# A change to a kernel

A Trainium2 kernel in raw Bass. Each change is traced through the code before it is run; then its result is given, and at the end why.

## The inputs

From the reference program:

~~~python
D_MODEL = 1024
BATCH = 1
SEQ = 512
DEPTH = 2
N_MIXERS = 2
N_RWKV_LAYERS = (DEPTH + 1) // 2
N_ATTN_LAYERS = DEPTH // 2
RWKV_HEAD_SIZE = 64
RWKV_HEADS = D_MODEL // RWKV_HEAD_SIZE
RWKV_DECAY_LORA = max(32, int(round(1.8 * D_MODEL ** 0.5 / 32)) * 32)
RWKV_AAA_LORA = max(32, int(round(1.8 * D_MODEL ** 0.5 / 32)) * 32)
RWKV_MV_LORA = max(32, int(round(1.3 * D_MODEL ** 0.5 / 32)) * 32)
RWKV_GATE_LORA = max(32, int(round(0.6 * D_MODEL ** 0.8 / 32)) * 32)
RWKV_LN_EPS = 64e-5
ATTN_HEAD_DIM = 64
ATTN_HEADS = D_MODEL // ATTN_HEAD_DIM
DILATION_PAIRS = ((128, 1), (512, 4), (2048, 16))
N_GROUPS = len(DILATION_PAIRS)
BAND_BLOCK = max(w // d for w, d in DILATION_PAIRS)
NUM_BUCKETS = 32
MAX_DISTANCE = max(w for w, _ in DILATION_PAIRS)
NEG_INF = -1e30
D_FF = -(-8 * D_MODEL // (3 * 256)) * 256
RMS_EPS = 1e-6
kernel_name = "hybrid_rwkv7_dilated_attn_trunk"
~~~

## The kernel

This version passes the check below. Parts that the changes do not touch are left out, as marked.

~~~python
import math
from contextlib import ExitStack
import numpy as np
import concourse.bass as bass
from concourse import mybir
F32 = mybir.dt.float32
F32R = mybir.dt.float32r
ALU = mybir.AluOpType
ACT = mybir.ActivationFunctionType
P = 128
S = 512
D = 1024
KC = D // P
HD = 64
NHP = D // P
NT = S // P
CH = 64
NCH = S // CH
F = 2816
FC = F // P
# ... lines 21 to 24 left out
RAW = 2
PAN = 3
LEAD = PAN - 1
VECS = ["mix0", "ffn0", "mix1", "ffn1", "mu0", "mu1", "mu2", "mu3", "mu4", "mu5",
        "w0", "a0", "k_k", "k_a", "r_k", "ln_w", "ln_b"]
PAN_K, PAN_V, PAN_R, PAN_WA, PAN_G = 0, 2, 3, 11, 12
# ... lines 31 to 50 stand in the diff
N_LEV = 6
C_HALF = C_LEV + (N_LEV - 1) * CH
C_RESET = C_HALF + CH
C_OH = C_RESET + 512
N_CONST = C_OH + 3 * 384
def shape_constants():
    c = np.zeros((P, N_CONST), np.float32)
    i = np.arange(P)
    same = lambda m: (i[:, None] // m) == (i[None, :] // m)
    c[:, C_ID:C_ID + P] = np.eye(P)
# ... lines 61 to 63 left out
    row, col = (i % CH)[:, None], np.arange(CH)[None, :]
# ... lines 65 to 77 left out
    for g in range(3):
# ... lines 79 to 89 left out
        at = C_OH + g * 384
# ... lines 91 to 98 left out
O_RAW = 0
O_WHI = O_RAW + RAW * 1024
O_WLO = O_WHI + PAN * 1024
O_CON = O_WLO + PAN * 1024
O_PV = O_CON + 512
N_PV = len(VECS) * KC + 6 + 5
O_SM = O_PV + 160
O_RSTD = O_SM + 96
O_X = O_RSTD + S
O_A = O_X + KC * S
O_B = O_A + 2 * KC * S
# ... lines 110 to 163 left out
O_FT = O_A + 6 * S
O_XG = O_B
# ... lines 166 to 175 left out
assert O_DW + S <= O_B
# ... lines 177 to 180 left out
O_PT = O_A
O_QH, O_QL, O_HEADR = O_A + 4 * S, O_A + 5 * S, TOTAL - P
N_PT = 4
# ... lines 184 to 190 stand in the diff
            for at, end in zip(cuts, cuts[1:]):
                with ExitStack() as placed:
                    if at:
                        placed.enter_context(nc.sbuf_tensor(f"before_{name}{at}", [P, at], dtype))
                    seen.append((at, end, placed.enter_context(nc.sbuf_tensor(f"{name}{at}", [P, end - at], dtype))))
            return seen
        def window(seen, off, n, lo, hi):
            for at, end, tensor in seen:
                if at <= off < end:
                    return tensor[lo:hi, off - at:off - at + n]
        as_f32, as_f32r = windows(F32, "f", F_CUTS), windows(F32R, "r", R_CUTS)
        ctx.enter_context(nc.sbuf_tensor("whole_map", [P, TOTAL], F32))
        banks = [ctx.enter_context(nc.psum_tensor(f"bank{i}", [P, 512], F32)) for i in range(8)]
# ... lines 204 to 210 left out
        def f(off, n=S, lo=0, hi=P):
            return window(as_f32, off, n, lo, hi)
        def r(off, n=S, lo=0, hi=P):
            return window(as_f32r, off, n, lo, hi)
        def rf(off, n=S, lo=0, hi=P):
            return r(off, n, lo, hi).bitcast(F32)
        def con(c, n=P, lo=0, hi=P):
            return f(O_CON + c, n, lo, hi)
        def vec(name, k, lo=0, hi=P):
            return f(O_PV + VECS.index(name) * KC + k, 1, lo, hi)
        def kol(c, lo=0, hi=P):
            return f(O_PV + c, 1, lo, hi)
        def xk(k):
            return f(O_X + k * S)
# ... lines 225 to 242 left out
        def proj_of_key(hp):
            return 2 * hp - 3
        def proj_of_value(hp):
            return 2 * hp - 2
        T_WO0 = PAN_PROJ
        T_IN0 = T_WO0 + KC
        T_OUT0 = T_IN0 + 2 * FC
        T_QKV = T_OUT0 + KC
        T_WO1 = T_QKV + 9 * NHP
# ... lines 252 to 267 stand in the diff
        SIDE = {0: [("w", 1), ("kk", 1), ("b_tr", 0), ("bonus", 1), ("akv", 0), ("mean", -1), ("var", -1),
                    ("first", 1), ("bsc", 1), ("ksc", 1), ("g", -1)],
                1: [("a", 1), ("v_tr", 0), ("a_tr", 0), ("k_tr", 0), ("akv", 0), ("first", 1), ("bsc", 1), ("ksc", 1)]}
        SIDE_TURN = {b: {use: n for n, use in enumerate(each_iteration(SIDE[b]))} for b in SIDE}
        def side_read(eng, b, name, hp):
            eng.wait_ge(s[f"bank{b}_free"], SIDE_TURN[b][name, hp] + 1)
        def projected(eng):
            for b in range(2):
                eng.wait_ge(s[f"tile_free{b}"], (T_WO0 + 1 - b) // 2)
# ... lines 277 to 283 left out
        def att_step(b, name, hp):
# ... lines 285 to 290 left out
            base = lambda it: 8 + 10 * (it - 1) if it else 0
            if name == "lse":
                return base(hp + 1) + (8 if hp < NHP - 1 else 1)
            if name == 8:
                return base(hp + 1)
            return base(hp) + (name + 1 + (name == 7) if hp else name)
        def att_read(eng, b, name, hp):
            eng.wait_ge(s[f"bank{b}_free"], att_turn(b, name, hp) + 1)
        NORM_ACC = [O_TMP + 2 * S] + [x + 5 * S for x in NORM_TMP]
        def p_of(t):
# ... lines 301 to 307 stand in the diff
                return PAN_QKV + t - T_QKV
            return PAN_OUT1 + (FC * (t - T_OUT1 + 1) - 1) // 8
        def full(eng, t):
            eng.wait_ge(s["dense"], TILE_AT[t])
        def freed(t):
            return s[f"tile_free{t % 2}"]
        block = ctx.enter_context(nc.Block())
        @block.sync
        def _(sp):
            for k in range(KC):
                sp.dma_start(hk(k), xT[k * P:(k + 1) * P, :]).then_inc(s[f"x_in{k}"], 16)
                if k == 0:
                    sp.dma_start(con(C_ONES), const[:, C_ONES:C_ONES + P]).then_inc(s["ones_in"], 16)
                if k == 1:
                    sp.dma_start(f(O_PV, N_PV), pvec).then_inc(s["vec_in"], 16)
            def panel(p):
                if p >= RAW and is_split(p - RAW):
                    sp.wait_ge(s["w_lo"], split_of(p - RAW) + 1)
                elif p >= RAW:
                    sp.wait_ge(s["dense"], PANEL_AT[p - RAW])
                sp.dma_start(f(O_RAW + p % RAW * 1024, 1024), stream[p]).then_inc(s[f"w_raw{p % RAW}"], 16)
            for p in range(PAN_PROJ + RAW):
                panel(p)
                if p == 1:
                    sp.dma_start(f(O_OH, 3 * 384, 0, 33), const[0:33, C_OH:C_OH + 3 * 384]).then_inc(s["oh_in"], 16)
                    sp.dma_start(f(O_REL, 48, 0, 33), rel33).then_inc(s["oh_in"], 16)
                    sp.dma_start(con(C_ID), const[:, C_ID:C_ID + P]).then_inc(s["con_in"], 16)
                    sp.dma_start(con(C_HEAD, 2 * P), const[:, C_HEAD:C_HEAD + 2 * P]).then_inc(s["con_in"], 16)
            full(sp, T_WO0 - 1)
            sp.dma_start(f(O_CM, N_CM), const[:, C_SCORE:C_OH]).then_inc(s["mask_in"], 16)
            def gate_weights(hp):
                if hp >= 2:
                    sp.wait_ge(s["a_ps"], hp - 1)
                sp.dma_start(f(O_LWA + hp % 2 * 2 * P, 2 * P).rearrange("p (l n) -> p l n", l=2),
                             lora_out[:, 0:2, hp * P:(hp + 1) * P]).then_inc(s[f"lwa_in{hp % 2}"], 16)
            def output_gate_weights(hp):
                if hp >= 2:
                    sp.wait_ge(s["g_ps"], hp - 1)
                sp.dma_start(f(O_LWG + hp % 2 * 2 * P, 2 * P).rearrange("p (l n) -> p l n", l=2),
                             lora_out[:, 2:4, hp * P:(hp + 1) * P]).then_inc(s[f"lwg_in{hp % 2}"], 16)
# ... lines 348 to 351 left out
            sp.wait_ge(s["bias_dma"], 48)
            for g in range(3):
                rows = bias_rows[g * 16 * 384:(g + 1) * 16 * 384]
                copies = bias_copies[g * 16 * P * 384:(g + 1) * 16 * P * 384]
                sp.dma_start(copies.rearrange("(h i u) -> h i u", h=16, i=P),
                             bass.AP(tensor=rows.tensor, offset=g * 16 * 384, ap=[[384, 16], [0, P], [1, 384]]))\
                    .then_inc(s["bias_rep"], 16)
            for k in range(-1, NHP - 1):
                if k + 3 < NHP:
                    gate_weights(k + 3)
                for p in (PAN_PROJ + 2 * (k + 2), PAN_PROJ + 2 * (k + 2) + 1):
                    if p < PAN_WO0 + RAW:
                        panel(p)
                if k >= 1:
                    output_gate_weights(k + 1)
# ... lines 367 to 372 stand in the diff
                if 0 <= hp < NHP and i in (7, 8):
                    h = i - 7
                    if hp == 0 and h == 0:
                        sp.wait_ge(s["bias_rep"], 48)
                        sp.wait_ge(s["hd_lo"], FC)
                        full(sp, T_QKV - 1)
                    if hp:
                        att_read(sp, 2 + h, (h, 3), hp - 1)
                    for g, at, width in ((0, 0, 2 * P), (1, 2 * P, P), (2, 3 * P, P)):
                        src = bass.AP(tensor=bias_copies.tensor, offset=(g * 16 + 2 * hp + h) * P * 384 + P - 1,
                                      ap=[[383, P], [1, width]])
                        sp.dma_start(f(O_BIAS + h * S + at, width), src).then_inc(s[f"bias_in{h}"], 16)
            out_k = out.rearrange("(k p) t -> k p t", p=P)
            for m in range(KC):
                sp.wait_ge(freed(T_OUT1 + m), (T_OUT1 + m) // 2 + 1)
                sp.dma_start(out_k[m], xk(m)).then_inc(s["out_done"], 16)
            sp.wait_ge(s["out_done"], 16 * KC)
        @block.tensor
        def _(pe):
            def mm(out, lhsT, rhs, start=True, stop=True):
                return nc.tensor.matmul(out, lhsT, rhs, start=start, stop=stop, skip_group_check=True)
# ... lines 394 to 402 stand in the diff
                    if j == 0 or col == 0:
                        pe.wait_ge(s["w_lo"], q + 1)
                    if gate:
                        pe.wait_ge(s[gate], gate0 + j + 1)
                    w_hi = r(O_WHI + q % PAN * 1024 + col * P, P)
                    w_lo = r(O_WLO + q % PAN * 1024 + col * P, P)
                    mm(bank[:, :], w_hi, rhs_hi(j), j == 0, False)
                    mm(bank[:, :], w_hi, rhs_lo(j), False, False)
                    last = mm(bank[:, :], w_lo, rhs_hi(j), False, j == chunks - 1)
                    if col == 7 or j == chunks - 1:
                        last.then_inc(s["dense"], 1)
            def norm_sum(n):
                pe.wait_ge(s["sq_sum"], KC * n)
                pe.wait_ge(s["ln_norm"], n)
                mm(NORM_SUM[:, :], con(C_ONES), f(NORM_ACC[n])).then_inc(s["norm_ps"], 1)
# ... lines 418 to 421 left out
            def raw(p, c):
                return f(O_RAW + p % RAW * 1024 + c * P, P)
            def plain(t, mixed, gate):
                if t >= 2:
                    pe.wait_ge(freed(t), t // 2)
                pe.wait_ge(s[f"w_raw{t % RAW}"], 16 * (t // RAW + 1))
# ... lines 428 to 430 left out
                last.then_inc(s["dense"], 1)
            def decay_and_gate(t):
                pe.wait_ge(freed(t), t // 2)
                pe.wait_ge(s[f"w_raw{t % RAW}"], 16 * (t // RAW + 1))
# ... lines 435 to 440 left out
                last.then_inc(s["dense"], 1)
# ... lines 442 to 448 left out
            for t in range(PAN_R, PAN_WA):
                product(t, 8 * t, lambda c: mix_hi(0, c), lambda c: mix_lo(0, c), KC,
                        "mix_lo" if t == PAN_R else None)
            decay_and_gate(PAN_WA)
# ... lines 453 to 459 stand in the diff
                p = PAN_PROJ + n
                if c == 0:
                    pe.wait_ge(s[f"w_raw{p % RAW}"], 16 * (p // RAW + 1))
                    if n:
                        pe.wait_ge(s["proj_sb"], n)
                mixed = O_MIXK if n % 2 else O_MIXV
                last = mm(banks[6][:, :], raw(p, c), f(mixed + c * S), c == 0, c == KC - 1)
                if c == KC - 1:
                    last.then_inc(s["dense"], 1)
            def fill(b, name, hp):
                if SIDE_TURN[b][name, hp]:
                    pe.wait_ge(s[f"bank{b}_free"], SIDE_TURN[b][name, hp])
# ... lines 472 to 490 left out
            def value_flip(hp):
                fill(1, "v_tr", hp)
                if hp:
                    pe.wait_ge(s["proj_sb"], proj_of_value(hp) + 1)
# ... lines 495 to 652 left out
            def walk(hp, c):
# ... lines 654 to 662 left out
                at = P + (c - 1) * CH if c < NCH - 1 else 0
# ... lines 664 to 686 left out
            for k in range(-1, NHP + 1):
# ... lines 688 to 761 left out
                if after:
                    k_scores(k + 1)
                project(k, 14)
# ... lines 765 to 780 stand in the diff
                            lambda c: r(O_HD + (FC + c) * S), FC, "hd_lo" if m == 0 else None, FC * n)
            feed_forward(0, T_IN0, PAN_IN0, T_OUT0, PAN_OUT0)
            def qkv(hp, g, kind):
                return O_QN + (hp % 2 * 6 + g * 2 + kind) * S
            def fill_att(b, name, hp):
                if att_turn(b, name, hp):
                    pe.wait_ge(s[f"bank{b}_free"], att_turn(b, name, hp))
            def projection_aux(hp, i):
                g, kind = divmod(i, 3)
# ... lines 790 to 797 left out
                else:
                    pe.wait_ge(freed(T_QKV + 9 * hp + i), (T_QKV + 9 * hp + i) // 2 + 1)
# ... lines 800 to 897 left out
            feed_forward(1, T_IN1, PAN_IN1, T_OUT1, PAN_OUT1)
        @block.scalar
        def _(act):
# ... lines 901 to 903 left out
                nc.scalar.preload_act_table_set("natural_log_exp_and_others")
            def split_high(panel):
                while ahead[0] < N_SPLIT and panel_of(ahead[0]) <= panel:
# ... lines 907 to 913 stand in the diff
                    ahead[0] += 1
            def rsqrt_norm(n):
                if n:
# ... lines 917 to 920 left out
                A(f(O_RSTD), NORM_SUM[:, :], ACT.Ln, bias=kol(K_EPS), scale=1.0 / D).then_inc(s["ln_norm"], 1)
                act.wait_ge(s["ln_norm"], n + 1)
                A(f(O_RSTD), f(O_RSTD), ACT.Exp, scale=-0.5).then_inc(s["rstd"], 1)
            def round_mixed(i):
                act.wait_ge(s["mix_t"], i + 1)
                A(mix_hi(*divmod(i, KC)), f(O_TMP + i % N_TMP * S), ACT.Copy).then_inc(s["mix_hi"], 1)
# ... lines 927 to 934 left out
            for k in range(KC):
# ... lines 936 to 938 left out
                A(f(O_XX + k * S), hk(k), ACT.Identity, scale=f(O_SM + 48 + k, 1)).then_inc(s["h_part"], 1)
            def take(t, off, func=ACT.Copy):
                full(act, t)
                A(f(off), banks[t % 2][:, :], func).then_inc(freed(t), 1)
            take(PAN_K, O_KIN)
            take(PAN_K + 1, O_KIN + S)
            for g in range(3):
                act.wait_ge(s["bias_ps"], g + 1)
                A(f(O_E + g * 384, 384, 0, 16), banks[2 + g][0:16, 0:384], ACT.Copy).then_inc(s["bias_sb"], 1)
# ... lines 948 to 961 left out
            for t in range(PAN_R, PAN_PROJ):
# ... lines 963 to 965 left out
                if t == PAN_WA:
                    full(act, t)
                    A(f(O_TW, S, 0, LORA), banks[t % 2][0:LORA, :], ACT.Tanh)
                    A(f(O_TA, S, LORA, P), banks[t % 2][LORA:P, :], ACT.Copy).then_inc(freed(t), 1)
                else:
                    take(t, *OUT[t])
            def side(b, ready, out, func=ACT.Copy, in_=None, **kw):
                act.wait_ge(*ready)
                return A(out, banks[b][:, :] if in_ is None else in_, func, **kw).then_inc(s[f"bank{b}_free"], 1)
            def half(off, e, n=S):
                return f(off, n, CH * e, CH * (e + 1))
            def key_squares(hp):
                if hp:
                    act.wait_ge(s["bonus_ps"], hp)
                if hp >= 2:
                    act.wait_ge(s["proj_sb"], proj_of_key(hp) + 1)
                A(f(O_Q1), kin(hp), ACT.Square, scale=vec("k_k", hp)).then_inc(s["kk_sq"], 1)
# ... lines 983 to 988 left out
            def key_norm(hp):
                side_read(act, 0, "kk", hp)
                A(f(O_RN), f(O_RN), ACT.Ln, scale=65536.0).then_inc(s["kk_ln"], 1)
                act.wait_ge(s["kk_ln"], hp + 1)
                A(f(O_RN), f(O_RN), ACT.Exp, scale=-0.5, bias=kol(K_KKB)).then_inc(s["kk_rs"], 1)
            def decays(hp):
                act.wait_ge(s["cc"], hp + 1)
                if hp:
                    act.wait_ge(s["ar_a"], hp)
                    act.wait_ge(s["scale"], hp)
# ... lines 999 to 1003 left out
                A(bc(f(O_SM, NCH), (1, NCH), (1, 1)), mid, ACT.Exp, scale=-KAPPA).then_inc(s["ep"], 1)
            def decays_back(hp):
                if hp:
                    act.wait_ge(s["bt"], hp)
                A(f(O_EM), f(O_CC), ACT.Exp, scale=KAPPA).then_inc(s["em"], 1)
# ... lines 1009 to 1022 left out
            def keep_inverse(hp, n):
                act.wait_ge(s["u_ps"], (N_LEV - 1) * hp + n)
                lo, hi = (0, P) if n < N_LEV - 1 else (0, CH)
                A(f(O_TU + hp % 2 * 2 * S, S, lo, hi), banks[4][lo:hi, :], ACT.Copy).then_inc(s["u0_sb"], 1)
            def keep_solution(hp):
                act.wait_ge(s["z_ps"], hp + 1)
                for e in range(2):
                    A(half(O_PQ + S, e), banks[4 + e][CH * e:CH * (e + 1), :], ACT.Copy).then_inc(s["z1_sb"], 1)
# ... lines 1031 to 1042 left out
            def keep_readout(hp):
                act.wait_ge(s["ry_ps"], hp + 1)
                for e in (1, 0):
                    if e == 0:
                        act.wait_ge(s["r2_sb"], 2 * hp + 1)
                    A(bc(f(O_Y + e * CH, S - e * CH), (P, NT), (1, CH)),
                      banks[4 + e][:, 4 * CH:8 * CH].rearrange("p (q i) -> p q i", q=NT), ACT.Copy)\
                        .then_inc(s["y0_sb"], 1)
# ... lines 1051 to 1053 left out
            def deviation(hp):
# ... lines 1055 to 1058 left out
                A(f(O_RS), f(O_RS), ACT.Exp, scale=-0.5).then_inc(s["y_rs"], 1)
            def keep_projected_key(hp):
                n = proj_of_key(hp)
                act.wait_ge(s["dense"], PANEL_AT[PAN_PROJ + n])
                act.wait_ge(s["kk"], hp - 1)
                act.wait_ge(s["kp"], hp - 1)
                A(kin(hp), banks[6][:, :], ACT.Copy).then_inc(s["proj_sb"], 1)
            def keep_projected_value(hp):
                n = proj_of_value(hp)
                act.wait_ge(s["dense"], PANEL_AT[PAN_PROJ + n])
                if hp >= 2:
# ... lines 1070 to 1079 stand in the diff
            for k in range(-1, NHP + 1):
                here, after, before = 0 <= k < NHP, k + 1 < NHP, k >= 1
                if after:
# ... lines 1083 to 1113 left out
                if before:
                    deviation(k - 1)
                if here:
# ... lines 1117 to 1133 stand in the diff
                split_high(p_of(t0 + KC) + LEAD)
                rsqrt_norm(n + 1)
            def feed_forward(n, t_in, t_out):
                for i in range(FC):
                    split_high(p_of(t_in + 2 * i) + LEAD)
                    act.wait_ge(freed(t_in + 2 * i), (t_in + 2 * i) // 2 + 1)
                    A(f(O_FT + (2 + i % 2) * S), f(O_FT + i % 2 * S), ACT.Silu).then_inc(s["silu"], 1)
                    split_high(p_of(t_in + 2 * i + 1) + LEAD)
                    act.wait_ge(s["hd"], FC * n + i + 1)
                    A(r(O_HD + i * S), f(O_FT + (6 + i % 2) * S), ACT.Copy).then_inc(s["hd_hi"], 1)
            residual(0, T_WO0)
            feed_forward(0, T_IN0, T_OUT0)
            residual(1, T_OUT0)
            def free(ins, b):
                ins.then_inc(s[f"bank{b}_free"], 1)
            def squares(hp, i):
                g, kind = divmod(i, 3)
                if kind < 2:
                    n, t = 6 * hp + 2 * g + kind, T_QKV + 9 * hp + i
                    act.wait_ge(freed(t), t // 2 + 1)
# ... lines 1154 to 1159 left out
                    A(r(O_QH), f(O_QQ), ACT.Copy).then_inc(s["q_sq_hi"], 1)
            def projection_aux(hp, i):
                g, kind = divmod(i, 3)
                act.wait_ge(s["aux_ps"], 9 * hp + i + 1)
                if kind < 2:
# ... lines 1165 to 1169 left out
                    A(f(O_QS), f(O_QS), ACT.Exp, scale=-0.5).then_inc(s["q_rs"], 1)
# ... lines 1171 to 1191 left out
            def combine(hp):
                att_read(act, 7, None, hp)
                A(r(O_O + hp * S), f(O_DF), ACT.Copy).then_inc(s["att_hi"], 1)
            A(r(O_HEADR, P), con(C_HEAD), ACT.Copy).then_inc(s["head_r"], 1)
# ... lines 1196 to 1234 left out
        def _(dve):
            V = nc.vector
            TT, STT, TS = V.tensor_tensor, V.scalar_tensor_tensor, V.tensor_scalar
            ahead = [0]
            def split_low(panel):
                while ahead[0] < N_SPLIT and panel_of(ahead[0]) <= panel:
                    q = ahead[0]
                    dve.wait_ge(s["w_hi"], q + 1)
                    TT(r(O_WLO + q % PAN * 1024, 1024), f(O_RAW + panel_of(q) % RAW * 1024, 1024),
                       rf(O_WHI + q % PAN * 1024, 1024), ALU.subtract).then_inc(s["w_lo"], 1)
                    ahead[0] += 1
# ... lines 1246 to 1325 left out
            def bonus_terms(hp):
                dve.wait_ge(s["kp"], hp + 1)
                dve.wait_ge(s["kk_ps"], hp + 1)
                STT(f(O_Q1), f(O_A + hp * S), vec("r_k", hp), f(O_KS), ALU.mult, ALU.mult).then_inc(s["rk"], 1)
            def scale_at(hp):
                return O_SM + (8, 16, 32)[hp % 3]
            def chunk_scales(hp):
                dve.wait_ge(s["ep"], hp + 1)
                TT(f(scale_at(hp), NCH - 1).rearrange("p (c o) -> p c o", o=1),
                   bc(f(O_EP + CH, NCH * (CH + 1) - CH), (CH + 1, NCH - 1), (1, 1)),
                   f(O_SM + 1, NCH - 1).rearrange("p (c o) -> p c o", o=1), ALU.mult).then_inc(s["scale"], 1)
            def bonus(hp):
# ... lines 1338 to 1340 left out
                if hp:
                    dve.wait_ge(s["proj_sb"], proj_of_value(hp) + 1)
# ... lines 1343 to 1355 left out
            def x_masked(hp, n):
                dve.wait_ge(s["x_ps"], (N_LEV - 1) * hp + n)
                for e in range(2):
                    lev = half(O_CM + C_LEV - C_SCORE + (n - 1) * CH, e, CH)
                    TT(bc(half(O_XI, e), (CH, 8), (1, CH)),
                       banks[2 + e][CH * e:CH * (e + 1), :].rearrange("p (t j) -> p t j", t=8),
                       bc(lev, (0, 8), (1, CH)), ALU.mult).then_inc(s["x_sb"], 1)
# ... lines 1363 to 1383 left out
            def readout(hp):
                dve.wait_ge(s["ry_ps"], hp + 1)
                for e in range(2):
                    if e:
                        dve.wait_ge(s["y0_sb"], 2 * hp + 1)
                    ar = f(O_AR + hp % 2 * 2 * S + P + e * CH, 2 * S - P - e * CH)
                    TT(bc(f(O_R2 + e * CH, S - e * CH), (P, NT), (1, CH)),
                       banks[4 + e][:, 0:4 * CH].rearrange("p (q i) -> p q i", q=NT),
                       bc(ar, (2 * P, NT), (1, CH)), ALU.add).then_inc(s["r2_sb"], 1)
            def walk(hp, c):
                dve.wait_ge(s["s_ps"], 6 * hp + c)
                STT(f(O_HB + c * P, P), banks[7][:, 0:P], f(scale_at(hp) + c, 1),
                    f(O_HB + c * P, P), ALU.mult, ALU.add).then_inc(s["s_sb"], 1)
            def add_states(hp):
                dve.wait_ge(s["y_ps"], hp + 1)
                dve.wait_ge(s["y0_sb"], 2 * (hp + 1))
                n = S - P
                TT(f(O_Y + CH, n), f(O_Y + CH, n), banks[7][:, P:S], ALU.add)
                TT(f(O_Y + CH + n, CH), f(O_Y + CH + n, CH), banks[7][:, 0:CH], ALU.add).then_inc(s["y_sb"], 1)
            def centre(hp):
                dve.wait_ge(s["mean_ps"], hp + 1)
                if hp:
                    side_read(dve, 0, "g", hp - 1)
                free(TT(f(O_YC), f(O_Y), banks[0][:, :], ALU.subtract), 0)
            def gated(hp):
                dve.wait_ge(s["fin"], hp + 1)
# ... lines 1410 to 1415 stand in the diff
                .then_inc(s["one_ka"], 1)
            dve.wait_ge(s["zeroed"], 2)
            for k in range(-1, NHP + 1):
# ... lines 1419 to 1434 left out
                    walk(k - 1, 3)
                if here:
# ... lines 1437 to 1442 stand in the diff
                    x_masked(k, 3)
                if before:
                    walk(k - 1, 5)
                if after:
                    bonus_terms(k + 1)
                if here:
# ... lines 1449 to 1454 stand in the diff
                    x_masked(k, 4)
                if before:
# ... lines 1457 to 1461 left out
                if before:
                    centre(k - 1)
# ... lines 1464 to 1500 stand in the diff
                split_low(p_of(t0 + KC) + LEAD)
            def feed_forward(n, t_in, t_out):
                def low(i):
                    dve.wait_ge(s["hd_hi"], FC * n + i + 1)
                    TT(r(O_HD + (FC + i) * S), f(O_FT + (6 + i % 2) * S), rf(O_HD + i * S), ALU.subtract)\
                        .then_inc(s["hd_lo"], 1)
                dve.wait_ge(s["rstd"], 2 * n + 2)
                for i in range(FC):
# ... lines 1509 to 1515 stand in the diff
                    TT(f(O_FT + (4 + i % 2) * S), banks[(t + 1) % 2][:, :], f(O_RSTD), ALU.mult)\
                        .then_inc(freed(t + 1), 1)
                    if i:
                        low(i - 1)
                    dve.wait_ge(s["silu"], c)
                    dve.wait_ge(freed(t + 1), (t + 1) // 2 + 1)
# ... lines 1522 to 1528 stand in the diff
            def att_free(ins, b):
                ins.then_inc(s[f"bank{b}_free"], 1)
            def take_projection(hp, i):
                g, kind = divmod(i, 3)
                t = T_QKV + 9 * hp + i
                full(dve, t)
# ... lines 1535 to 1547 left out
                TT(out, in0, in1, ALU.mult).then_inc(freed(t), 1)
            def by_residue(off):
                return bc(f(off), (1, P), (P, 4))
            def norm_projection(hp, i):
                g, kind = divmod(i, 3)
                if kind < 2:
# ... lines 1554 to 1558 left out
                    gain = f(O_SM + 90 + g, 1) if kind == 0 else kol(len(VECS) * KC + 3 + g)
                    if g:
                        STT(by_residue(to), bc(f(O_QR + n % 2 * S), (4, P), (1, 4)), gain,
                            bc(f(O_QS), (4, P), (1, 4)), ALU.mult, ALU.mult).then_inc(s["qk_norm"], 1)
# ... lines 1563 to 1580 left out
            def negate_max(hp, h, half):
                sm = O_SM + 40 * h + 4 * half
                att_read(dve, 2 + h, (h, 2 * half + 1), hp)
                TS(f(sm + 8, 4), f(sm, 4), -1.0, None, ALU.mult).then_inc(s[f"neg_max{h}"], 1)
            def normalize(hp, h, half):
# ... lines 1586 to 1590 left out
                if half:
                    TT(f(sm + 32, 4), f(sm + 8, 4), f(sm + 32, 4), ALU.subtract).then_inc(s[f"lse{h}"], 1)
                else:
                    TT(f(sm + 32, 4), f(sm, 4), f(sm + 32, 4), ALU.add).then_inc(s[f"lse{h}"], 1)
                dve.wait_ge(s["inv_sum"], inv)
                for n in range(4):
                    first = P if n == half == 0 else 0
                    tile = f(O_P + h * 4 * S + (4 * half + n) * 2 * P + first, 2 * P - first)
                    TS(tile, tile, f(sm + 24 + n, 1), None, ALU.mult).then_inc(s[f"probs{h}"], 1)
            def combine(hp):
# ... lines 1601 to 1604 left out
                TT(pr(O_DF), pr(O_OA), ob, ALU.subtract).then_inc(s["o_step"], 1)
                dve.wait_ge(s["o_step"], 2 * hp + 1)
                att_read(dve, 4, "lse", hp)
                TT(f(O_DF), f(O_DF), f(O_DW), ALU.mult).then_inc(s["o_step"], 1)
# ... lines 1609 to 1645 left out
            for m in range(KC):
# ... lines 1647 to 1649 left out
                TT(xk(m), banks[t % 2][:, :], xk(m), ALU.add).then_inc(freed(t), 1)
        @block.gpsimd
        def _(pool):
            TT, TS = nc.gpsimd.tensor_tensor, nc.gpsimd.tensor_scalar
            STT = nc.gpsimd.scalar_tensor_tensor
# ... lines 1655 to 1668 left out
            def gate_key(hp):
# ... lines 1670 to 1672 left out
                TS(f(O_KS), f(O_SA), vec("k_a", hp), f(O_SM + 24 + hp, 1), ALU.mult, ALU.add).then_inc(s["kscale"], 1)
                pool.wait_ge(s["kscale"], hp + 1)
                if hp >= 2:
                    pool.wait_ge(s["proj_sb"], proj_of_key(hp) + 1)
                TT(f(O_KS), f(O_KS), kin(hp), ALU.mult).then_inc(s["kp"], 1)
# ... lines 1678 to 1683 left out
            def scaled_receptance(hp):
# ... lines 1685 to 1687 left out
                TT(ar(hp, 1), by_chunk(O_A + hp * S), ep(1), ALU.mult).then_inc(s["ar_r"], 1)
            def scaled_removal(hp):
                pool.wait_ge(s["kk"], hp + 1)
                TT(ar(hp, 0), by_chunk(O_KK), ep(0), ALU.mult).then_inc(s["ar_a"], 1)
                TT(f(O_SA), f(O_SA), f(O_KK), ALU.mult).then_inc(s["b_vec"], 1)
            def scaled_keys(hp):
# ... lines 1694 to 1698 left out
                TT(f(O_BT + hp % 2 * S), f(O_SA), f(O_EM), ALU.mult).then_inc(s["bt"], 1)
                pool.wait_ge(s["kp"], hp + 1)
                TT(f(O_KT + hp % 2 * S), f(O_KS), f(O_EM), ALU.mult).then_inc(s["kt"], 1)
            def first_units(hp):
                for b in range(2):
                    side_read(pool, b, "first", hp)
                for e in range(2):
                    u = bc(f(O_TU + hp % 2 * 2 * S + e * S), (CH, 8), (1, CH))
                    TT(u, u, bc(unit, (0, 8), (1, CH)), ALU.add).then_inc(s["ui"], 1)
            def b_units(hp):
                for b in range(2):
                    side_read(pool, b, "bsc", hp)
                b = bc(f(O_BU + hp % 2 * 2 * S, 2 * S), (P, 8), (1, CH))
                TT(b, b, bc(unit, (0, 8), (1, CH)), ALU.add).then_inc(s["bi"], 1)
            def finish(hp):
                pool.wait_ge(s["y_rs"], hp + 1)
                side_read(pool, 0, "mean", hp)
                side_read(pool, 0, "bonus", hp)
                TT(f(O_YC), f(O_YC), f(O_RS), ALU.mult).then_inc(s["y_step"], 1)
                pool.wait_ge(s["y_step"], 2 * hp + 1)
# ... lines 1719 to 1727 stand in the diff
                    gate_key(k + 1)
                    centred_decays(k + 1)
                    scaled_receptance(k + 1)
                    scaled_removal(k + 1)
                    scaled_keys(k + 1)
                if before:
                    finish(k - 1)
# ... lines 1735 to 1742 stand in the diff
def kernel(**inputs):
    import concourse.bacc as bacc
    from concourse.bass_utils import run_bass_kernel_spmd as run
    a = {k: np.asarray(v) for k, v in inputs.items()}
    def tiles(w):
        k, m = w.shape
        return w.reshape(k // P, P, m // P, P).transpose(2, 0, 1, 3).reshape(-1, P, P)
    def padded(w, rows, cols):
        out = np.zeros((rows, cols), np.float32)
        out[:w.shape[0], :w.shape[1]] = w
        return out
    w_in = [a["ffn_w_in"][i].reshape(D, 2, FC, P).transpose(0, 2, 1, 3).reshape(D, 2 * F) for i in range(2)]
    qkv = a["attn_w_qkv"][0].reshape(D, 9, NHP, P).transpose(0, 2, 1, 3).reshape(D, 9 * D)
# ... lines 1756 to 1765 stand in the diff
    lora = np.stack([padded(w, P, D) for w in (w2a2, w2a2, g2[:P], g2[P:])], axis=1)
    vecs = [a["mix_norm"][0], a["ffn_norm"][0], a["mix_norm"][1], a["ffn_norm"][1], *a["rwkv_mu"][0],
            a["rwkv_w0"][0], a["rwkv_a0"][0], a["rwkv_k_k"][0], a["rwkv_k_a"][0], a["rwkv_r_k"][0],
            a["rwkv_ln_w"][0], a["rwkv_ln_b"][0]]
    pvec = np.zeros((P, N_PV), np.float32)
    for i, v in enumerate(vecs):
        pvec[:, i * KC:(i + 1) * KC] = v.reshape(KC, P).T
    at = len(vecs) * KC
    for g in range(3):
        pvec[:, at + g] = np.tile(a["attn_q_gain"][0, g], 2)
        pvec[:, at + 3 + g] = np.tile(a["attn_k_gain"][0, g], 2)
# ... lines 1777 to 1783 stand in the diff
    ins = [nc.dram_tensor(k, v.shape, mybir.dt.from_np(v.dtype), kind="ExternalInput").ap() for k, v in arrays.items()]
    out = nc.dram_tensor("outT", (D, S), F32, kind="ExternalOutput").ap()
    trunk(nc, *ins, out)
    got = run(nc, [arrays], core_ids=[0]).results[0]["outT"]
    return np.ascontiguousarray(got.T)[None]
~~~

## The check

Each version is built for the chip and then run in the instruction-level simulator with its race detector on. The run must end, and the outputs must be finite and agree with the reference within bounds. A version can fail by a data race, a semaphore race, a deadlock, NaN or inf, wrong values, a read of memory that it has not written, or a refusal by the build. The simulator fills memory that was never written with NaN and refuses most reads of bytes that still belong to an earlier tile.

## Change 1, to the kernel above

~~~diff
--- before.py
+++ after.py
@@ -31,20 +31,24 @@
 PAN_PROJ = PAN_G + 2
 N_PROJ = 2 * NHP - 3
 PAN_WO0 = PAN_PROJ + N_PROJ
-PAN_IN0 = PAN_WO0 + KC
+EARLY_WO = [(m, c) for m, n in enumerate((5, 5, 5, 6, 6, 7, 7, 7)) for c in range(n)]
+LAST_WO = [(m, c) for m, n in enumerate((5, 5, 5, 6, 6, 7, 7, 7)) for c in range(n, KC)]
+N_EARLY = len(EARLY_WO) // 8
+assert len(EARLY_WO) == 48 and len(LAST_WO) == 16
+PAN_IN0 = PAN_WO0 + N_EARLY
 PAN_OUT0 = PAN_IN0 + 2 * FC
 PAN_QKV = PAN_OUT0 + FC
 PAN_WO1 = PAN_QKV + 9 * NHP
 PAN_IN1 = PAN_WO1 + KC
 PAN_OUT1 = PAN_IN1 + 2 * FC
 N_PAN = PAN_OUT1 + FC
-N_SPLIT = N_PAN - PAN_R - 1 - N_PROJ
+N_SPLIT = N_PAN - PAN_R - 1 - N_PROJ - N_EARLY
 def is_split(p):
-    return PAN_R <= p < PAN_WA or PAN_G <= p < PAN_PROJ or p >= PAN_WO0
+    return PAN_R <= p < PAN_WA or PAN_G <= p < PAN_PROJ or p >= PAN_IN0
 def split_of(p):
-    return p - PAN_R - (p > PAN_WA) - (N_PROJ if p >= PAN_WO0 else 0)
+    return p - PAN_R - (p > PAN_WA) - (N_PROJ + N_EARLY if p >= PAN_IN0 else 0)
 def panel_of(q):
-    return q + PAN_R + (q >= PAN_WA - PAN_R) + (N_PROJ if q >= PAN_PROJ - PAN_R - 1 else 0)
+    return q + PAN_R + (q >= PAN_WA - PAN_R) + (N_PROJ + N_EARLY if q >= PAN_PROJ - PAN_R - 1 else 0)
 C_ID, C_ONES, C_HEAD, C_MEAN = 0, 128, 256, 384
 C_SCORE, C_FIRST = 512, 640
 C_LEV = 768
@@ -184,7 +188,7 @@
 assert O_P + 8 * S <= TOTAL and O_PT + N_PT * S <= O_QR
 F_CUTS = (0, O_A, O_C1, O_EP, O_VTOK, TOTAL)
 R_CUTS = (0, O_A, O_C1, O_HD + 4 * S, O_HD + 37 * S, TOTAL)
-def trunk(nc, xT, stream, lora_out, pvec, const, rel33, out):
+def trunk(nc, xT, stream, wo_last, lora_out, pvec, const, rel33, out):
     with ExitStack() as ctx:
         def windows(dtype, name, cuts):
             seen = []
@@ -252,16 +256,24 @@
         T_IN1 = T_WO1 + KC
         T_OUT1 = T_IN1 + 2 * FC
         TILE_AT, PANEL_AT, steps = [], [], 0
-        for chunks, tiles in ((KC, T_WO0), (KC, -N_PROJ), (KC, KC + 2 * FC), (FC, KC), (KC, T_OUT1 - T_QKV), (FC, KC)):
+        for chunks, tiles in ((KC, T_WO0), (KC, -N_PROJ - N_EARLY), (1, KC), (KC, 2 * FC), (FC, KC),
+                              (KC, T_OUT1 - T_QKV), (FC, KC)):
             for n in range(chunks * abs(tiles)):
                 if n % 8 == 7 or n % chunks == chunks - 1:
                     steps += 1
-                if n % 8 == 7:
+                if n % 8 == 7 and chunks > 1:
                     PANEL_AT.append(steps)
                 if n % chunks == chunks - 1 and tiles > 0:
                     TILE_AT.append(steps)
         assert len(PANEL_AT) == N_PAN
-        YO_AT = {NHP - 2: [0, 1, 2], NHP - 1: [3, 4, 5], NHP: [6, 7]}
+        EARLY_AT = {NHP - 2: 0, NHP - 1: 15, NHP: 31, NHP + 1: 48}
+        LAST_AT = split_of(PAN_IN0 + 2) % PAN * 1024
+        def early_bank(m):
+            return banks[5 if m == 6 else 6]
+        def bank_of(t):
+            if T_WO0 <= t < T_IN0:
+                return banks[2 + (t - T_WO0) % 3]
+            return banks[5 if t == T_IN0 + 2 else t % 2]
         def each_iteration(uses):
             return [(name, k + ahead) for k in range(-1, NHP + 1) for name, ahead in uses
                     if 0 <= k + ahead < NHP]
@@ -301,7 +313,7 @@
             if t < T_WO0:
                 return t
             if t < T_OUT0:
-                return t + N_PROJ
+                return t - T_IN0 + PAN_IN0
             if t < T_QKV:
                 return PAN_OUT0 + (FC * (t - T_OUT0 + 1) - 1) // 8
             if t < T_OUT1:
@@ -367,6 +379,8 @@
             sp.wait_ge(s["dense"], PANEL_AT[PAN_PROJ + proj_of_value(NHP - 1)])
             for k in range(KC):
                 sp.dma_start(xk(k), xT[k * P:(k + 1) * P, :]).then_inc(s["x_again"], 16)
+            sp.dma_start(f(O_WHI + LAST_AT, 1024), wo_last[0]).then_inc(s["wo_last"], 16)
+            sp.dma_start(f(O_WLO + LAST_AT, 1024), wo_last[1]).then_inc(s["wo_last"], 16)
             for p in range(PAN_WO0 + RAW, N_PAN):
                 panel(p)
                 hp, i = divmod(p - PAN_QKV, 9)
@@ -394,9 +408,9 @@
             def flip(out, in_):
                 return nc.tensor.transpose(out, in_, con(C_ID))
             def product(t, q0, rhs_hi, rhs_lo, chunks, gate=None, gate0=0, part=None):
-                if t >= 2 and part in (None, 0):
+                if t >= 2 and part in (None, 0) and not T_IN0 <= t <= T_IN0 + 2:
                     pe.wait_ge(freed(t), t // 2)
-                bank = banks[t % 2]
+                bank = bank_of(t)
                 for j in range(chunks) if part is None else [part]:
                     p, col = divmod(q0 + j, 8)
                     q = split_of(p)
@@ -453,7 +467,29 @@
             for t in range(PAN_G, PAN_PROJ):
                 product(t, 8 * t, lambda c: mix_hi(1, c), lambda c: mix_lo(1, c), KC,
                         "mix_lo" if t == PAN_G else None, KC)
+            def output_early(k, step):
+                at = EARLY_AT[k] + step
+                last_step = (k, step) == (NHP, 2 * KC - 1)
+                for i in range(at, min(at + 1 + last_step, EARLY_AT[k + 1])):
+                    m, c = EARLY_WO[i]
+                    p, col = divmod(i, 8)
+                    if col == 0:
+                        pe.wait_ge(s[f"w_raw{(PAN_WO0 + p) % RAW}"], 16 * ((PAN_WO0 + p) // RAW + 1))
+                    if c == 0 and m == 0:
+                        pe.wait_ge(s["proj_sb"], N_PROJ)
+                    elif c == 0 and m != 6:
+                        pe.wait_ge(s["wo_part"], min(m, 6))
+                    if m == 0 or (m, c) in ((3, 5), (5, 6)):
+                        side_read(pe, 0, "g", c)
+                    tile_end = i + 1 == len(EARLY_WO) or EARLY_WO[i + 1][0] != m
+                    last = mm(early_bank(m)[:, :], raw(PAN_WO0 + p, col), f(O_A + c * S), c == 0, tile_end)
+                    if col == 7:
+                        last.then_inc(s["dense"], 1)
+                    elif tile_end:
+                        last.then_inc(s["wo_ps"], 1)
             def project(k, step):
+                if k >= NHP - 2:
+                    output_early(k, step)
                 n, c = 2 * (k + 1) + step // KC, step % KC
                 if n >= N_PROJ:
                     return
@@ -765,16 +801,41 @@
                 if before:
                     output_gate(k - 1)
                 project(k, 15)
+            def output_last(m, chunks):
+                for c in chunks:
+                    p, col = divmod(LAST_WO.index((m, c)), 8)
+                    w = (O_WLO if p else O_WHI) + LAST_AT + col * P
+                    last = mm(bank_of(T_WO0 + m)[:, :], f(w, P), f(O_A + c * S),
+                              (m, c - 1) not in LAST_WO, c == KC - 1)
+                    if c == KC - 1:
+                        last.then_inc(s["dense"], 1)
+            def first_pair(c):
+                for t in (T_IN0, T_IN0 + 1):
+                    product(t, 8 * (PAN_IN0 + t - T_IN0), lambda c: r(O_XG + c * S), lambda c: r(O_XG + (KC + c) * S),
+                            KC, "xg_lo", 0, c)
+            pe.wait_ge(s["wo_last"], 32)
+            pe.wait_ge(s["y0_sb"], 2 * NHP)
+            side_read(pe, 0, "g", NHP - 2)
+            for m in range(3):
+                output_last(m, range(5, KC - 1))
             for b in range(2):
                 pe.wait_ge(s[f"bank{b}_free"], len(SIDE_TURN[b]))
             for m in range(KC):
-                product(T_WO0 + m, 8 * (PAN_WO0 + m), lambda c: r(O_A + (KC + c) * S), lambda c: r(O_A + c * S),
-                        KC, "yo_lo" if m == 0 else None)
+                if m >= 3:
+                    pe.wait_ge(freed(T_WO0 + m - 3), (T_WO0 + m - 3) // 2 + 1)
+                    output_last(m, [c for n, c in LAST_WO if n == m])
+                else:
+                    output_last(m, [KC - 1])
+                if m >= 4:
+                    first_pair(m - 4)
+            for c in range(4, KC):
+                first_pair(c)
+            norm_sum(1)
             def feed_forward(n, t_in, pan_in, t_out, pan_out):
-                for i in range(2 * FC):
+                for i in range(2 if n == 0 else 0, 2 * FC):
                     product(t_in + i, 8 * (pan_in + i), lambda c: r(O_XG + c * S), lambda c: r(O_XG + (KC + c) * S),
                             KC, "xg_lo" if i == 0 else None, KC * (2 * n))
-                    if i == 0:
+                    if i == 0 and n:
                         norm_sum(2 * n + 1)
                 for m in range(KC):
                     product(t_out + m, 8 * pan_out + FC * m, lambda c: r(O_HD + c * S),
@@ -907,7 +968,9 @@
                     q = ahead[0]
                     p = panel_of(q)
                     act.wait_ge(s[f"w_raw{p % RAW}"], 16 * (p // RAW + 1))
-                    if q >= PAN:
+                    if p == PAN_IN0 + 2:
+                        full(act, T_IN0 - 1)
+                    elif q >= PAN:
                         act.wait_ge(s["dense"], PANEL_AT[panel_of(q - PAN)])
                     A(r(O_WHI + q % PAN * 1024, 1024), f(O_RAW + p % RAW * 1024, 1024), ACT.Copy)\
                         .then_inc(s["w_hi"], 1)
@@ -1070,10 +1133,6 @@
                     act.wait_ge(s["v_tr"], hp - 1)
                     side_read(act, 0, "bonus", hp - 2)
                 A(f(vin(hp)), banks[6][:, :], ACT.Copy).then_inc(s["proj_sb"], 1)
-            def output_high(hp):
-                act.wait_ge(s["dense"], PANEL_AT[PAN_PROJ + proj_of_key(NHP - 1)])
-                side_read(act, 0, "g", hp)
-                A(r(O_A + (KC + hp) * S), f(O_A + hp * S), ACT.Copy).then_inc(s["yo_hi"], 1)
             projected(act)
             for it in range(2):
                 act.wait_ge(s["zeroed"], it + 1)
@@ -1117,17 +1176,17 @@
                     keep_solution(k)
                     keep_transitions(k)
                     keep_readout(k)
-                for hp in YO_AT.get(k, []):
-                    output_high(hp)
-                if k >= NHP - 2:
-                    split_high(PAN_WO0 + 1)
             def residual(n, t0):
+                gain = ["ffn0", "mix1", "ffn1"][n]
                 for m in range(KC):
-                    split_high(p_of(t0 + m) + LEAD)
+                    if n:
+                        split_high(p_of(t0 + m) + LEAD)
+                    elif m in (0, 2):
+                        split_high(PAN_IN0 + m // 2)
                     i = KC * n + m
                     base = NORM_TMP[n]
-                    act.wait_ge(s["xg_t"], i + 1)
-                    A(r(O_XG + m * S), f(base + i % 2 * S), ACT.Copy).then_inc(s["xg_hi"], 1)
+                    act.wait_ge(freed(t0 + m), (t0 + m) // 2 + 1)
+                    A(r(O_XG + m * S), xk(m), ACT.Identity, scale=vec(gain, m)).then_inc(s["xg_hi"], 1)
                     if i >= 2:
                         act.wait_ge(s["sq_sum"], i - 1)
                     A(f(base + (2 + i % 2) * S), xk(m), ACT.Square).then_inc(s["sq"], 1)
@@ -1410,6 +1469,14 @@
                 dve.wait_ge(s["g_ps"], hp + 1)
                 dve.wait_ge(s["ar_r"], hp + 1)
                 free(TT(f(O_A + hp * S), f(O_YC), banks[0][:, :], ALU.mult), 0)
+            def partial(m):
+                if m == 0:
+                    dve.wait_ge(s["x_again"], 16 * KC)
+                if m == KC - 1:
+                    dve.wait_ge(s["dense"], PANEL_AT[PAN_IN0 - 1])
+                else:
+                    dve.wait_ge(s["wo_ps"], m + 1)
+                TT(xk(m), early_bank(m)[:, :], xk(m), ALU.add).then_inc(s["wo_part"], 1)
             projected(dve)
             dve.wait_ge(s["mask_in"], 16)
             TS(f(O_SM + 24, KC), f(O_PV + VECS.index("k_a") * KC, KC), -1.0, 1.0, ALU.mult, ALU.add)\
@@ -1437,6 +1504,8 @@
                     keep_inverse(k, 2)
                 if before:
                     walk(k - 1, 4)
+                if k == NHP:
+                    partial(5)
                 if after:
                     unit_key(k + 1)
                 if here:
@@ -1449,6 +1518,10 @@
                     keep_inverse(k, 3)
                 if before:
                     walk(k - 1, 6)
+                if k == NHP - 2:
+                    partial(0)
+                if k == NHP - 1:
+                    partial(3)
                 if after:
                     chunk_scales(k + 1)
                 if here:
@@ -1464,37 +1537,45 @@
                 if here:
                     x_masked(k, 5)
                     keep_inverse(k, 5)
+                    if k == NHP - 2:
+                        partial(1)
                     keep_solution(k)
                 if after:
                     first_masks(k + 1)
                 if here:
                     transitions(k)
                     readout(k)
+                if k == NHP - 1:
+                    partial(4)
                 if after:
                     score_masks(k + 1, "bsc", O_BU)
                     score_masks(k + 1, "ksc", O_KU)
+                if k == NHP - 2:
+                    partial(2)
+                if k == NHP:
+                    partial(6)
                 if before:
                     gated(k - 1)
-                if k >= NHP - 2:
-                    split_low(PAN_WO0 + 1)
+                if k == NHP:
+                    partial(7)
             def residual(n, t0):
                 base = NORM_TMP[n]
                 gain = ["ffn0", "mix1", "ffn1"][n]
                 def low(m):
                     i = KC * n + m
                     dve.wait_ge(s["xg_hi"], i + 1)
-                    TT(r(O_XG + (KC + m) * S), f(base + i % 2 * S), rf(O_XG + m * S), ALU.subtract)\
+                    STT(r(O_XG + (KC + m) * S), xk(m), vec(gain, m), rf(O_XG + m * S), ALU.mult, ALU.subtract)\
                         .then_inc(s["xg_lo"], 1)
                     add_squares(KC + i, base + (2 + i % 2) * S, NORM_ACC[n + 1], m == 0)
                 for m in range(KC):
-                    i = KC * n + m
-                    split_low(p_of(t0 + m) + LEAD)
+                    if n:
+                        split_low(p_of(t0 + m) + LEAD)
+                    elif m in (0, 2):
+                        split_low(PAN_IN0 + m // 2)
+                    if n == 0:
+                        dve.wait_ge(s["wo_part"], m + 1)
                     full(dve, t0 + m)
-                    TT(xk(m), banks[(t0 + m) % 2][:, :], xk(m), ALU.add).then_inc(freed(t0 + m), 1)
-                    dve.wait_ge(freed(t0 + m), (t0 + m) // 2 + 1)
-                    if m >= 2:
-                        dve.wait_ge(s["xg_lo"], i - 1)
-                    TS(f(base + i % 2 * S), xk(m), vec(gain, m), None, ALU.mult).then_inc(s["xg_t"], 1)
+                    TT(xk(m), bank_of(t0 + m)[:, :], xk(m), ALU.add).then_inc(freed(t0 + m), 1)
                     if m:
                         low(m - 1)
                 low(KC - 1)
@@ -1509,7 +1590,7 @@
                     t, c = t_in + 2 * i, FC * n + i + 1
                     split_low(p_of(t) + LEAD)
                     full(dve, t)
-                    TT(f(O_FT + i % 2 * S), banks[t % 2][:, :], f(O_RSTD), ALU.mult)\
+                    TT(f(O_FT + i % 2 * S), bank_of(t)[:, :], f(O_RSTD), ALU.mult)\
                         .then_inc(freed(t), 1)
                     split_low(p_of(t + 1) + LEAD)
                     full(dve, t + 1)
@@ -1522,7 +1603,6 @@
                     TT(f(O_FT + (6 + i % 2) * S), f(O_FT + (4 + i % 2) * S), f(O_FT + (2 + i % 2) * S), ALU.mult)\
                         .then_inc(s["hd"], 1)
                 low(FC - 1)
-            dve.wait_ge(s["x_again"], 16 * KC)
             residual(0, T_WO0)
             feed_forward(0, T_IN0, T_OUT0)
             residual(1, T_OUT0)
@@ -1719,9 +1799,6 @@
                 TS(f(O_YC), f(O_YC), vec("ln_w", hp), vec("ln_b", hp), ALU.mult, ALU.add).then_inc(s["y_step"], 1)
                 pool.wait_ge(s["y_step"], 2 * hp + 2)
                 TT(f(O_YC), f(O_YC), f(O_BN + hp % 3 * S), ALU.add).then_inc(s["fin"], 1)
-            def output_low(hp):
-                pool.wait_ge(s["yo_hi"], hp + 1)
-                TT(r(O_A + hp * S), f(O_A + hp * S), rf(O_A + (KC + hp) * S), ALU.subtract).then_inc(s["yo_lo"], 1)
             for k in range(-1, NHP + 1):
                 after, before = k + 1 < NHP, k >= 1
                 if after:
@@ -1735,8 +1812,6 @@
                 if after:
                     first_units(k + 1)
                     b_units(k + 1)
-                for hp in YO_AT.get(k, []):
-                    output_low(hp)
             for n in range(6 * NHP):
                 pool.wait_ge(s["q_sq_hi"], n + 1)
                 TT(r(O_QL), f(O_QQ), rf(O_QH), ALU.subtract).then_inc(s["q_sq_lo"], 1)
@@ -1756,10 +1831,12 @@
     g1 = padded(a["rwkv_g1"][0], D, 2 * P)
     wk, wv = (a["rwkv_w_rkv"][0, i].reshape(D, NHP, P) for i in (1, 2))
     projections = [w for hp in range(1, NHP) for w in (wv[:, hp], wk[:, hp + 1] if hp + 1 < NHP else None)]
+    wo = tiles(a["rwkv_w_o"][0])
+    early, late = ([m * KC + c for m, c in which] for which in (EARLY_WO, LAST_WO))
     parts = [wk[:, 0], wk[:, 1], wv[:, 0], a["rwkv_w_rkv"][0, 0],
-             np.concatenate([a["rwkv_w1"][0], a["rwkv_a1"][0]], axis=1), g1, *projections[:N_PROJ], a["rwkv_w_o"][0], w_in[0],
+             np.concatenate([a["rwkv_w1"][0], a["rwkv_a1"][0]], axis=1), g1, *projections[:N_PROJ], wo[early], w_in[0],
              a["ffn_w_out"][0], qkv, a["attn_w_o"][0], w_in[1], a["ffn_w_out"][1]]
-    stream = np.concatenate([tiles(w) for w in parts])
+    stream = np.concatenate([w if w.ndim == 3 else tiles(w) for w in parts])
     stream = np.ascontiguousarray(stream.reshape(N_PAN, 8, P, P).transpose(0, 2, 1, 3)).reshape(N_PAN, P, 8 * P)
     g2 = a["rwkv_g2"][0]
     w2a2 = np.concatenate([a["rwkv_w2"][0], a["rwkv_a2"][0]], axis=0)
@@ -1777,7 +1854,8 @@
     pvec[:, K_EPS], pvec[:, K_LNEPS], pvec[:, K_KKB] = 1e-6, 64e-5, 8 * math.log(2)
     pvec[:, K_ONE] = 1.0
     arrays = {
-        "xT": np.ascontiguousarray(a["x"][0].T), "stream": stream, "lora_out": lora, "pvec": pvec,
+        "xT": np.ascontiguousarray(a["x"][0].T), "stream": stream,
+        "wo_last": np.ascontiguousarray(wo[late].reshape(2, 8, P, P).transpose(0, 2, 1, 3)).reshape(2, P, 8 * P), "lora_out": lora, "pvec": pvec,
         "const": shape_constants(), "rel33": np.concatenate([a["rel_bias"], np.ones((1, 48), np.float32)]),
     }
     nc = bacc.Bacc("TRN2", target_bir_lowering=False, num_devices=1)
~~~

### Trace

1. Hunks in order.
 - Constants: EARLY_WO (48 blocks), LAST_WO (16), N_EARLY = 6; is_split, split_of and panel_of skip 13 + 6 panels.
 - Signature: `wo_last`. Tables: TILE_AT and PANEL_AT are rebuilt; EARLY_AT, LAST_AT, early_bank and bank_of are new.
 - p_of: `t - T_IN0 + PAN_IN0`.
 - sync: two DMAs into O_WHI/O_WLO + LAST_AT, semaphore wo_last.
 - tensor: product's wait exemption, output_early, output_last, first_pair, norm_sum(1) moved.
 - scalar: a split_high special case, output_high removed, residual reads xk directly.
 - vector: partial(m), residual reworked, x_again wait moved. gpsimd: output_low removed. Host: stream and wo_last.

2. Panel counts. PAN_PROJ = 14, N_PROJ = 13, PAN_WO0 = 27, PAN_IN0 = 33. split_of(33) = 33-3-1-19 = 10; panel_of(10) = 10+3+1+19 = 33, consistent. q = 8 and 9 come from panels 12 and 13: split_of(12) = 8, split_of(13) = 9, and panel_of(9) = 13. PAN_WA = 11 is unsplit, so split_of(10) = 7 and split_of(12) = 8. Rings: q 9 in slot 0, 10 in slot 1, 11 in slot 2. LAST_AT = split_of(35) % 3 = 12 % 3 = 0, so slot 0, last held by q = 9 (panel 13).

3. Step tables. T_WO0 counts the tiles before w_o. First 14 tiles give steps 1..14; then 19 panels give 15..33. The (1, KC) entry adds 8 steps, one per tile because n % 1 == 0, appending TILE_AT 34..41 and no PANEL_AT. Then 44 tiles of 8 chunks give both. N_PAN counts 14+19+44+22+... with no w_o panels in the middle: matches the assertion. With T_WO0 = 14, T_IN0 = 22, p_of(T_IN0) = 33.

4. Do dense increments follow this order? Which is first at k = NHP-2 = 6? n = 2(k+1) + step//8 = 14 ≥ 13, so project returns from k = 6 on. At k = 5, n = 12 and 13; 13 returns. So all 13 projections precede early work. Early panels 27..32 raise dense at col 7 to 28..33. output_last raises 34..41, interleaved with first_pair. first_pair(c) raises dense at col 7 or j == 7 only: c = 7, after every w_o tile; T_IN0 gives 42, T_IN0+1 gives 43. Order holds.

5. early tile ends: cumulative 5,10,15,21,27,34,41,48. When col == 7 at a tile end only dense increments: only i = 47, m = 7. partial(7) waits `PANEL_AT[PAN_IN0 - 1]` = 33. The other seven ends give wo_ps 1..7; partial(m) waits m+1 for m ≤ 6. Correct.

6. Early schedule. k = 6 covers i = 0..14 in steps 0..14 (step 15 would be i = 15, stop 15, empty). k = 7 covers 15..30 in 16 steps. k = 8 covers 31..47: 17 items; step 15 covers i = 46 and 47 through last_step. All 48 run provided project(k, ·) is called for 16 steps at k = 8. `project(k, 15)` stands after `if before`, so at k = 8 it runs; the other calls are largely unseen, though `project(k, 14)` is likewise unconditional.

7. Are y inputs ready? m = 0 reads c = 0..4 with side_read "g", c. At k = 6 gated(5) is produced late in that iteration; c ≤ 4 was gated at k = 5. Tile (3,5) is i = 20, in k = 7: gated(5) finished in k = 6. Tile (5,6): i = 21..26 is m = 4, 27..33 is m = 5, so (5,6) is i = 33, step 2 of k = 8; gated(6) ran at the end of k = 7. (4,5) and (3,5) share c = 5. c = 7 appears only in LAST. Bank 0's wait names the gated increment, since bank 0's free turn for "g" is by DVE. No deadlock from these.

8. Bank 6 turnover. m = 0 waits proj_sb 13, the last ACT read of bank 6. m = 1..5 wait wo_part ≥ m. m = 6 goes in bank 5 without any bank wait of its own, and m = 7 waits wo_part ≥ 6, that is partial(5), the last bank 6 reader. Bank 5 for m = 6: i = 34..40, steps 3..9 of k = 8. Who used bank 5 last? For hp = 7, at k = 7: keep_readout reads banks[4+e] on ACT, readout reads it on DVE. The walk at k = 8 uses bank 7. Is PE ordered behind those readers? PE waited side_read "g",6 for (5,6) at i = 33: gated(6) follows readout(7) on the DVE queue at k = 7 (readout(k) is printed before gated(k-1)). DVE readout for e = 1 waits `y0_sb ≥ 2*hp+1` = 15, which is ACT's e = 1 copy of bank 5, since ACT runs `for e in (1, 0)`. So gated(6)'s increment follows the DVE readout of bank 5 in queue order. Is completion in order? Strict FIFO and gated waits on other semaphores. So bank 5 is free: ACT's read by y0_sb 15, DVE's by r2_sb before gated.

9. Bank 5 then serves tile T_IN0+2 in product without freed wait. It runs after first_pair; partial(6) must have read. residual waits wo_part ≥ m+1, and xg_lo 8 gates first_pair, so PE is behind wo_part 8. The tile T_IN0+2 = 24 first use is safe. t = 25 waits freed(25) ≥ 12: freed1 counts even to T_IN0+1.

10. Exempt tiles T_IN0, T_IN0+1 use banks 0 and 1 while banks 2..4 hold w_o. PE waits `bank{b}_free ≥ len(SIDE_TURN[b])` before. Inner T_IN0+3 uses bank 1 after freed(25)//2 = 12: tiles 1,3,...,23 is 12 frees, so tile 23 has been read. T_IN0+4 = 26 uses bank 0, waits freed0 ≥ 13, tiles 0..24, includes tile 22's read. Good.

11. Banks 2..4 for output_last of m = 0..2. Before it PE waits y0_sb ≥ 16 and g of hp 6. Bank 4: ACT's e = 0 read is y0_sb 16, which waits r2_sb ≥ 15, DVE's e = 0 read of bank 4. Banks 2 and 3: x_masked and keep_solution at k = 7 precede readout(7) on DVE; transitions too, as printed. ACT's keep_transitions precedes keep_readout. Matmuls for m < 3 start with range(5, 7): c = 5, 6; start flag holds at c = 5. Then c = 7 after the bank waits, which include gated(7). Tiles m = 3, 4 begin at c = 6 (for m = 3,4: n = 6), `(m, 5) not in LAST_WO` true; m = 5..7 begin at 7. Reuse m ≥ 3 waits freed of m-3: tile 14's freed 14//2+1 = 8. Good. LAST_WO.index: 3+3+3+2+2 = 13, plus 3 = 16; p = 0 in WHI, 1 in WLO.

12. wo_last DMA writes slot 0 of WHI/WLO, last read by panel 13's matmuls. sync has waited dense of PAN_PROJ + 12 = panel 26, on PE after panel 13. ACT and DVE accesses of that slot precede via w_hi and w_lo. Next writer: split_high at q = 12, p = PAN_IN0+2 = 35, waits `full(act, T_IN0 - 1)` = 41, the last output_last. But q = 10 and 11 occupy slots 1 and 2: waits PANEL_AT[panel_of(7)] and [panel_of(8)], long past. q = 13 waits PANEL_AT of panel 33. Window tags: matmul reads f32 `f(w, P)`; O_WHI lies below O_A, one f window. Safe.

13. Raw ring. panel(p) for split p-RAW waits w_lo of p-2; for p in 27..32+2, p-RAW is unsplit and panel(p) waits dense PANEL_AT[p-2]. Panels 27 and 28 go in the k loop with p < PAN_WO0 + RAW. Panel 33 waits dense of 31. Slots hold. ACT's split of 33 waits w_raw 16*(16+1). Deadlock? sync queues x_again and wo_last before panel 29, waiting only dense of panel 26.

14. x_again target: O_X bytes are rewritten after panel 26; partial(0) waits 128. Before, the first use was the same DVE add. Are other users of O_X at k ≥ 6 over? The transfer is unchanged and already ran there.

15. partial positions on DVE: partial(0) at k = 6 after walk(5,6) needs PE step 4; partial(1) before keep_solution(6) needs i = 9; partial(2) needs i = 14. Could PE wait on DVE first? PE's m = 1 at i = 5 (step 5) waits wo_part 1. DVE reaches partial(0) after walk(k-1,6); PE step 5 may precede the matmuls that later DVE work needs, but DVE must reach partial(0) without PE work past step 5. The PE loop's step placement, lines 688 to 761, is left out, so it cannot be closed. At k = 8, partial(5) after walk(7,4) needs step 2; partial(6) needs step 9; partial(7) follows gated(7).

16. Is partial(7) after gated(7) circular? m = 7's blocks use c ≤ 6 only, and wait wo_part 6 = partial(5). Not circular. m = 6's partial precedes gated(7).

17. residual on DVE: adds into xk after wo_part m+1, then frees. ACT waits freed(t0+m), t//2+1, reads xk. For m: tile 14 gives freed0 ≥ 8. low(m-1) runs STT reading xk and O_XG hi, waiting xg_hi; DVE's own xk write is covered as xg_hi follows freed. Operands: two SBUF tensors, legal. r bitcast output float32r as before. xg_hi write of O_XG = O_B: do PE or pool still use O_B bytes? O_XG lies in O_B and O_A+... For n = 0 the bytes formerly were written at the same place; ACT starts after tile 14's add, which follows gated(7).

18. Does O_XG overlap live data? Output y lies at O_A + c*S for c < 8, below O_B = O_A + 16S, so pending w_o reads are untouched. Pool's last O_B readers feed gated(7). For n = 1 and 2, product needs banks: bank_of gives t % 2, and XG reuse is behind earlier full tiles as before. Base ring for squares: `sq_sum ≥ i - 1` kept; the old ring's O_TMP-like xg_t buffer is simply unused.

19. norm_sum(1) waits sq_sum ≥ 8 and ln_norm 1, writes NORM_SUM; that bank's alias is left out. ACT's rsqrt_norm(1) follows residual; DVE waits rstd 2. Split ordering: DVE residual splits 33 and 34 at m = 0 and 2, ACT likewise; first_pair(0) at m = 4 waits w_lo 11 and 12. It needs xg_lo 1, given by low(0) at m = 1. output_last m = 4 needs tile m = 1 freed. Flows. Then ACT's split of 35 waits dense 41, at `split_high(p_of(t0+KC)+LEAD)`, panel 35, after residual: PE reaches 41 needing freed of tile 18 and, for first_pair(0) to first_pair(2), w_lo 12 and xg_lo 3. xg_lo 8 does not depend on it. No cycle.

20. Every counted chain closes. The riskiest new access is PE's m = 6 write into bank 5, closed by side_read "g", 6 behind readout(7). The open remainder is the hidden PE placement against partial(0..7), a possible deadlock, and NORM_SUM's hidden bank. The positions of partial, each some walk steps behind, look matched to the PE order, so a pass is forecast.

Verdict before the run: it passes the check (chance of passing: 75 in 100).

### Result

The version deadlocked.

~~~text
DeadlockException: Deadlock detected!
simulate(): machine quiescent with 15 timeline(s) still parked — deadlock:
  Core 0: DVE waits for PE, PE waits for DVE.
  Core 0: DVE is stuck at I-16344 (TensorScalarPtr, kernel.py:1454): s_ps (Sem179) is 35 and must be >= 36. PE I-4861 (Matmult, kernel.py:407) would add 1, but comes 4 instructions after I-4855, where PE is stuck; 12 more instructions would add to it.
  Core 0: PE is stuck at I-4855 (Matmult, kernel.py:407): wo_part (Sem188) is 0 and must be >= 1. DVE I-16347 (TensorTensor, kernel.py:1479) would add 1, but comes 2 instructions after I-16344, where DVE is stuck; 7 more instructions would add to it.
  Core 0: SP is stuck at I-155 (DMACopy, kernel.py:358
~~~

## Trying a fix

DVE waits at 1454, in `walk(5, 6)`, for s_ps 36 = 6*5 + 6. PE, whose matmul I-4861 would raise it, is parked at I-4855 on wo_part 1: block (1, 0), i = 5, step 5 of k = 6. The added `partial(0)`, which gives that count, stands after the walk. Tile 0 ended at step 4, so `partial(0)` can precede `walk(k - 1, 6)`; `partial(3)` needs step 5, also ahead of PE's sixth walk, and has the same misplacement. The cut SP line, 358, fits `output_gate_weights(7)`, which waits g_ps 6. PE likely gives it after step 14, yet the x_again loads that `partial(0)` needs come behind it on SP: a second cycle. They must be issued before that wait; panel 26's dense step already guards O_X.

~~~diff
--- before.py
+++ after.py
@@ -375,9 +375,10 @@
                     if p < PAN_WO0 + RAW:
                         panel(p)
+                if k == NHP - 2:
+                    sp.wait_ge(s["dense"], PANEL_AT[PAN_PROJ + proj_of_value(NHP - 1)])
+                    for m in range(KC):
+                        sp.dma_start(xk(m), xT[m * P:(m + 1) * P, :]).then_inc(s["x_again"], 16)
                 if k >= 1:
                     output_gate_weights(k + 1)
-            sp.wait_ge(s["dense"], PANEL_AT[PAN_PROJ + proj_of_value(NHP - 1)])
-            for k in range(KC):
-                sp.dma_start(xk(k), xT[k * P:(k + 1) * P, :]).then_inc(s["x_again"], 16)
             sp.dma_start(f(O_WHI + LAST_AT, 1024), wo_last[0]).then_inc(s["wo_last"], 16)
             sp.dma_start(f(O_WLO + LAST_AT, 1024), wo_last[1]).then_inc(s["wo_last"], 16)
@@ -1517,10 +1518,10 @@
                 if here:
                     keep_inverse(k, 3)
-                if before:
-                    walk(k - 1, 6)
                 if k == NHP - 2:
                     partial(0)
                 if k == NHP - 1:
                     partial(3)
+                if before:
+                    walk(k - 1, 6)
                 if after:
                     chunk_scales(k + 1)
~~~

The message shows PE past step 4 while DVE stood before the sixth walk, so `partial(0)` there finds wo_ps 1, and x_again now needs only panel 26, finished at k = 5. `partial(3)` likewise needs only step 5. All counts stay the same. Two risks rest on left-out lines: another reader of the O_X bytes that only the g_ps wait held off, and the place of PE's steps 9 to 12 against `partial(1)` and `partial(4)`. A pass is more likely than not. Chance of passing: 71 in 100.

The patched version passed the check.

The pass fits both cycles being gone; neither hunk ran alone, and the patched version was not run on a chip. It cures the fault and keeps the change; at k = 6 the sixth walk now stands behind `partial(0)` on DVE. That `partial(3)` "has the same misplacement" rests on left-out lines; its move may only add order. "x_again now needs only panel 26" is false: SP also passes `output_gate_weights(6)`, which waits `g_ps` 5.

## Why change 1 failed

The deciding rule is that each engine's queue is in order: a wait may count only on increments that need nothing queued behind that wait. It comes from the code and the message, and it holds through a third queue, as SP's with `x_again`. The Trainium skill's page on hangs names unsatisfiable waits as a cause, so a chip would hang too. Before the change `x_again` was awaited only after DVE's loop, and no DVE partial gated `project`.

The trace in hindsight. Step 15 set down the exact condition, "DVE must reach partial(0) without PE work past step 5", then left it open, and step 20 called the positions "matched to the PE order" with nothing shown. PE's place for the walk matmul is indeed not printed.

A deadlock could still be forecast through SP. Step 13 is false where it says "sync queues x_again and wo_last before panel 29, waiting only dense of panel 26". The loop `for k in range(-1, NHP - 1)` ends with k = 6 and `output_gate_weights(k + 1)`, whose `sp.wait_ge(s["g_ps"], hp - 1)` asks for 6 ahead of those loads. On PE, `output_gate(k - 1)` is printed shortly before `project(k, 15)`, while step 5 of the early blocks already needs `partial(0)` and so `x_again`. The body of `output_gate` is left out, but `gated` waits `g_ps` ≥ hp + 1 for the same head pair.

Step 14 checked the bytes of the reload, not when it is issued. Step 20's "Every counted chain closes" falls with step 13. The patched version puts `partial(0)` and the loads ahead of the waits that held them up.

To carry over. When a wait is added inside an interleaved loop on one engine, follow its producer back through every queue it depends on, the DMA issuer's earlier waits included, and check that none needs work the waiting engine issues later.
